# A change to a kernel

A Trainium2 kernel in raw Bass for eight cores. Each change is traced through the code before it is run; then its result is given, and at the end why.

## The inputs

From the reference program:

~~~python
D_MODEL = 1024
BATCH = 8
SEQ = 2048
DEPTH = 1
DEC_BATCH = 16
DEC_SEQ = 64
PAST_LEN = 4096
CHUNK = 64
D_MIX = D_MODEL
D_SSM = D_MIX // 2
SSM_GROUP = 16
N_SSM_GROUPS = D_SSM // SSM_GROUP
SSM_STATE = 64
D_ATT = D_MIX - D_SSM
N_HEADS = 4
HEAD_DIM = D_ATT // (2 * N_HEADS)
V_DIM = 2 * HEAD_DIM
D_IN = D_SSM + 3 * D_ATT
N_MEM = 256
N_MEM_HEADS = 4
MEM_HEAD_DIM = D_MODEL // N_MEM_HEADS
D_FF = 2816
Q_BLOCK = 128
EPS = 1e-6
F32 = jnp.float32
def setup_inputs(seed: int = 0) -> dict:
    key = jax.random.key(seed)
    keys = iter(jax.random.split(key, 48))
    def nrm(shape, scale=1.0):
        return scale * jax.random.normal(next(keys), shape, F32)
    def gain(shape):
        return 1.0 + nrm(shape, 0.02)
    G, P, H = N_SSM_GROUPS, SSM_STATE, SSM_GROUP
    n_idx = jnp.arange(P, dtype=F32)
    inp = {}
    inp["x_prompt"] = nrm((BATCH, SEQ, D_MODEL))
    inp["x_sample"] = nrm((DEC_BATCH, DEC_SEQ, D_MODEL))
    inp["cache_attn_k"] = nrm((DEPTH, DEC_BATCH, PAST_LEN, N_HEADS, 2 * HEAD_DIM))
    inp["cache_attn_v"] = nrm((DEPTH, DEC_BATCH, PAST_LEN, N_HEADS, V_DIM))
    inp["state_s5_re"] = nrm((DEPTH, DEC_BATCH, G, P), 0.5)
    inp["state_s5_im"] = nrm((DEPTH, DEC_BATCH, G, P), 0.5)
    inp["cache_mem_k"] = nrm((DEPTH, DEC_BATCH, N_MEM, N_MEM_HEADS, MEM_HEAD_DIM))
    inp["cache_mem_v"] = nrm((DEPTH, DEC_BATCH, N_MEM, N_MEM_HEADS, MEM_HEAD_DIM))
    inp["mem_prompt"] = nrm((BATCH, N_MEM, D_MODEL))
    inp["g_ffn1"] = gain((DEPTH, D_MODEL))
    inp["w_ffn1_gu"] = nrm((DEPTH, D_MODEL, 2 * D_FF), D_MODEL ** -0.5)
    inp["w_ffn1_d"] = nrm((DEPTH, D_FF, D_MODEL), D_FF ** -0.5)
    inp["g_mix"] = gain((DEPTH, D_MODEL))
    inp["w_in"] = nrm((DEPTH, D_MODEL, D_IN), D_MODEL ** -0.5)
    inp["ssm_a_re"] = -0.5 + nrm((DEPTH, G, P), 0.01)
    inp["ssm_a_im"] = math.pi * n_idx + nrm((DEPTH, G, P), 0.01)
    inp["ssm_log_dt"] = jax.random.uniform(next(keys), (DEPTH, G), F32, math.log(1e-3), math.log(1e-1))
    inp["ssm_b_re"] = nrm((DEPTH, G, P, H), (2 * H) ** -0.5)
    inp["ssm_b_im"] = nrm((DEPTH, G, P, H), (2 * H) ** -0.5)
    inp["ssm_c_re"] = nrm((DEPTH, G, H, P), (2 * P) ** -0.5)
    inp["ssm_c_im"] = nrm((DEPTH, G, H, P), (2 * P) ** -0.5)
    inp["ssm_d"] = nrm((DEPTH, D_SSM))
    inp["w_glu"] = nrm((DEPTH, D_SSM, D_SSM), D_SSM ** -0.5)
    inp["b_glu"] = nrm((DEPTH, D_SSM), 0.01)
    inp["lambda_q"] = nrm((DEPTH, 2, HEAD_DIM), 0.1)
    inp["lambda_k"] = nrm((DEPTH, 2, HEAD_DIM), 0.1)
    inp["g_subln"] = gain((DEPTH, V_DIM))
    inp["w_out"] = nrm((DEPTH, D_MIX, D_MODEL), D_MIX ** -0.5)
    inp["g_mem"] = gain((DEPTH, D_MODEL))
    inp["g_cross"] = gain((DEPTH, D_MODEL))
    inp["w_cq"] = nrm((DEPTH, D_MODEL, D_MODEL), D_MODEL ** -0.5)
    inp["w_ck"] = nrm((DEPTH, D_MODEL, D_MODEL), D_MODEL ** -0.5)
    inp["w_cv"] = nrm((DEPTH, D_MODEL, D_MODEL), D_MODEL ** -0.5)
    inp["w_co"] = nrm((DEPTH, D_MODEL, D_MODEL), D_MODEL ** -0.5)
    inp["g_ffn2"] = gain((DEPTH, D_MODEL))
    inp["w_ffn2_gu"] = nrm((DEPTH, D_MODEL, 2 * D_FF), D_MODEL ** -0.5)
    inp["w_ffn2_d"] = nrm((DEPTH, D_FF, D_MODEL), D_FF ** -0.5)
    inp["g_final"] = gain((D_MODEL,))
    return inp
~~~

## The kernel

This version passes the check below. Parts that the changes do not touch are left out, as marked.

~~~python
import math
from contextlib import ExitStack
import numpy as np
import concourse.bass as bass
import concourse.mybir as mybir
from concourse.bass_utils import run_bass_kernel_spmd
F32 = mybir.dt.float32
BF16 = mybir.dt.bfloat16
I32 = mybir.dt.int32
AF = mybir.ActivationFunctionType
ALU = mybir.AluOpType
NCORES = 8
D = 1024
KC = 8
TP = 2048
TS = 128
T = TP + TS
DFF = 2816
NHC = 22
# ... lines 20 to 22 left out
TB = [(0, 512), (512, 1024), (1024, 1536), (1536, 2048), (2048, 2176)]
# ... lines 24 to 27 left out
SBS = [(0, 1024), (1024, T)]
# ... lines 29 to 42 left out
        self.name, self.sem, self.step = name, sem, step
# ... lines 44 to 47 left out
    def up(self, key):
        assert key not in self.count, (self.name, key)
        self.n += self.step
        self.count[key] = self.n
        return self.step
    def wait_ge(self, e, key):
        v = self.step if self.counted is None else self.counted[key]
        if self.past.get(e.engine, 0) < v:
            e.wait_ge(self.sem, v)
            self.past[e.engine] = v
ENGINE_SIGNALS = [
    "const_pool", "const_dve",
    "x_tr", "x_put_dve", "x_put_act",
# ... lines 61 to 67 stand in the diff
    "a_acc", "a_sacc", "a_d", "a_sd", "a_fold", "a_sod", "a_ssq", "a_rate", "a_y", "a_ytr", "a_yput",
    "c_mtr", "c_mput_dve", "c_mput_act", "c_kmm", "c_kput", "c_tmm", "c_tput", "c_vput",
# ... lines 70 to 81 left out
class Kernel:
    def __init__(self, counted):
# ... lines 84 to 106 left out
        self.alz = scratch("alz", (1, 2048), BF16)
# ... lines 108 to 110 left out
        self.G = {}
        for nm in ENGINE_SIGNALS:
            self.G[nm] = Sig(nm, es.enter_context(nc.semaphore(nm)), 1, counted and counted[nm])
        for nm in DMA_SIGNALS:
            self.G[nm] = Sig(nm, es.enter_context(nc.semaphore(nm)), 16, counted and counted[nm])
        self.pp = [es.enter_context(nc.psum_tensor("pp%d" % i, [128, 1024], F32)) for i in range(4)]
        self.ps = [self.pp[i // 2][:, i % 2 * 512:i % 2 * 512 + 512] for i in range(8)]
# ... lines 118 to 143 left out
    def at(self, name, word, n, dtype=F32):
        size = 4 if dtype == F32 else 2
        assert word % 4 == 0 and word * 4 + n * size <= 212848, (name, word, n)
        return self.nc.alloc_sbuf_tensor_at(name, [128, n], dtype, offset=SBUF_BASE + 4 * word)
    def place(self):
        at = self.at
# ... lines 150 to 154 left out
        self.eps = at("eps", 432, 2)
# ... lines 156 to 162 left out
        self.wd = [at("wd%d" % i, 39744 + 5632 * i, NHC * 512, BF16) for i in range(2)]
        self.sq = [at("sq%d" % i, 51008 + 256 * i, 512, BF16) for i in range(2)]
# ... lines 165 to 173 stand in the diff
        self.sh0 = at("s5h0", 52960, 64)
        self.sg0 = at("s5g0", 53024, 64)
# ... lines 176 to 182 stand in the diff
        self.xt1 = at("s5xt1", 43968, 1024)
# ... lines 184 to 196 stand in the diff
        self.gs = [at("s5gs%d" % i, 51648 + 128 * i, 128) for i in range(2)]
        self.outs = at("s5outs", 51904, 96)
        self.yt = [at("s5yt%d" % i, (17344, 45504)[i], 272) for i in range(2)]
        self.yg = [at("s5yg%d" % i, 46016 + 1088 * i, T, BF16) for i in range(4)]
        self.ost = at("s5ost", 43968, 768)
        self.ygT = at("ygT", 3584, 4 * T, BF16)
# ... lines 203 to 215 stand in the diff
        self.k_ib = at("k_ib", 48576, 64)
# ... lines 217 to 226 left out
        self.vtc = [at("vtc%d" % i, (28608, 2496)[i], 2064, BF16) for i in range(2)]
# ... lines 228 to 255 left out
        self.oc = at("ocT", 26048, KC * T, BF16)
# ... lines 257 to 262 left out
    def h(self, kc, c0, c1):
# ... lines 264 to 269 stand in the diff
    def raw(self, t, p0, npart, off, dims, step=1):
        if isinstance(t, bass.AP):
            row, off, t = t.ap[0][0], t.offset + off, t.tensor
        else:
            row = t.shape[1]
        return bass.AP(tensor=t, offset=p0 * row + off, ap=[[step * row, npart]] + [list(d) for d in dims])
# ... lines 276 to 337 left out
        G = self.G
# ... lines 339 to 342 left out
        G = self.G
        G["const_dve"].wait_ge(e, "idb")
        G["d_gc"].wait_ge(e, len(NORMS) - 1)
        e.transpose(self.ps[6][:, 0:48], self.grow[0:48, :], self.idf[0:48, 0:48]).then_inc(G["s_tr"].sem, G["s_tr"].up("gains"))
    def dve_gains(self, e):
        G = self.G
# ... lines 349 to 352 left out
        G = self.G
# ... lines 354 to 356 left out
        G = self.G
# ... lines 358 to 372 left out
        G = self.G
# ... lines 374 to 388 left out
        G = self.G
        g, k = self.x_signal(i)
        g.wait_ge(e, k)
        before = i - 1 if i >= 5 else i - 2 if 2 <= i < 4 else None
# ... lines 393 to 404 left out
        G = self.G
# ... lines 406 to 409 left out
        G = self.G
# ... lines 411 to 414 left out
        G = self.G
# ... lines 416 to 429 left out
        G = self.G
        c0, c1 = TB[b]
# ... lines 432 to 443 left out
    def dve_norm_x(self, e, b):
        G = self.G
        c0, c1 = TB[b]
        G["x_put_act"].wait_ge(e, 4 * b + 3)
# ... lines 448 to 461 stand in the diff
            elif self.act_norm_before is not None and not own:
                G["n_mm"].wait_ge(e, (self.act_norm_before, 6 + kc))
            e.activation(out=self.norm_sq(key, kc)[:, 0:w], in_=src(kc), func=AF.Square
                         ).then_inc(G["n_sq"].sem, G["n_sq"].up((key, kc)))
# ... lines 466 to 478 stand in the diff
    pe_norm_before = None
    def pe_norm(self, e, key, w):
        G = self.G
        G["const_dve"].wait_ge(e, "idb")
        if self.pe_norm_before is not None:
            G["n_ln"].wait_ge(e, self.pe_norm_before)
        for kc in range(KC):
            G["n_sq"].wait_ge(e, (key, kc))
            e.matmul(self.ps[7][:, 0:w], lhsT=self.onesb[:, :], rhs=self.norm_sq(key, kc)[:, 0:w], start=kc == 0,
                     stop=kc == KC - 1).then_inc(G["n_mm"].sem, G["n_mm"].up((key, kc)))
        self.pe_norm_before = key
    def dve_norm(self, e, key, norm, src, dst, w):
# ... lines 491 to 497 stand in the diff
        G = self.G
        G["n_rs"].wait_ge(e, key)
        x = e.scalar_tensor_tensor(out=dst, in0=src, scalar=self.gain(norm, kc), in1=self.rs[:, 0:512], op0=ALU.mult, op1=ALU.mult)
        if kc == KC - 1:
            x.then_inc(G["n_xn"].sem, G["n_xn"].up(key))
    def ffn_blocks(self, si):
        s0, s1 = SBS[si]
# ... lines 505 to 519 left out
        G = self.G
# ... lines 521 to 524 left out
        for si in range(2):
# ... lines 526 to 560 left out
    def pe_ffn(self, e, f):
        G = self.G
        ring = []
        for si in range(2):
            s0, s1 = SBS[si]
            nc_ = s1 - s0
            for n, (hc, b, c0, c1) in enumerate(self.ffn_pairs(f, si)):
# ... lines 568 to 586 left out
                m.then_inc(G["f_up"].sem, G["f_up"].up((f, si, hc, b)))
# ... lines 588 to 597 left out
            G["f_mul"].wait_ge(e, ring[-1])
# ... lines 599 to 603 left out
            for n, (half, b, c0, c1, oc) in enumerate(downs):
                w, o = c1 - c0, oc % 4
                pt = self.ps[4 + n % 2]
                wv = self.wd[half][:, :].rearrange("p (h n) -> p h n", n=512)
                G["d_wdB" if half else "d_wdA"].wait_ge(e, f)
                if n >= 2:
                    G["f_res"].wait_ge(e, (f, si, downs[n - 2][1], downs[n - 2][4]))
                elif si == 1:
                    G["f_res"].wait_ge(e, (f, 0, 1, 7))
                for hc in range(NHC):
                    m = e.matmul(pt[:, 0:w], lhsT=wv[:, hc, o * 128:(o + 1) * 128],
                                 rhs=self.fm(self.h1, hc, c0 - s0, c1 - s0, nc_), start=hc == 0, stop=hc == NHC - 1)
                m.then_inc(G["f_down"].sem, G["f_down"].up((f, si, half, b, oc)))
# ... lines 617 to 622 stand in the diff
        G = self.G
        ring = []
# ... lines 625 to 628 left out
        for si in range(2):
            for n, (hc, b, c0, c1) in enumerate(self.ffn_pairs(f, si)):
# ... lines 631 to 633 left out
                if len(ring) >= 2:
                    G["f_mul"].wait_ge(e, ring[-2])
# ... lines 636 to 640 left out
                if f == 1 and si == 0:
# ... lines 642 to 645 left out
                    if n == 2:
                        self.act_norm_rate(e, ("f", 1, 1), 512)
            if si == 0:
                if f == 1:
                    G["x_put_dve"].wait_ge(e, 16)
# ... lines 651 to 656 stand in the diff
            b, c0, c1 = self.ffn_blocks(1)[n // 4 - 1]
            self.dve_norm(e, ("f", f, b), "g_ffn%d" % f, lambda kc: self.h(kc, c0, c1),
                          lambda kc: self.fm(self.xn, kc, c0 - s0, c1 - s0, s1 - s0), c1 - c0)
    def dve_ffn(self, e, f):
        G = self.G
        small = self.dve_s5_small(e) if f == 1 else iter(())
        steps = 0
        ring = 0
        for si in range(2):
            s0, s1 = SBS[si]
            for n, (hc, b, c0, c1) in enumerate(self.ffn_pairs(f, si)):
# ... lines 668 to 670 left out
                if f == 1 and si == 0 and n == 20:
                    G["d_alibi"].wait_ge(e, "all")
                G["f_up"].wait_ge(e, (f, si, hc, b))
# ... lines 674 to 686 left out
            if si == 0:
# ... lines 688 to 690 left out
                G["f_up"].wait_ge(e, (f, 0, NHC - 1, 1))
            for n, (half, b, c0, c1, oc) in enumerate(self.ffn_downs(si)):
                G["f_down"].wait_ge(e, (f, si, half, b, oc))
                e.scalar_tensor_tensor(out=self.h(oc, c0, c1), in0=self.ps[4 + n % 2][:, 0:c1 - c0], scalar=0.5,
                                       in1=self.h(oc, c0, c1), op0=ALU.mult, op1=ALU.add
# ... lines 696 to 769 stand in the diff
        self.pe_s5_in_sample(e)
        self.pe_s5_in(e, 1)
        self.pe_kv(e)
        self.pe_s5_out(e)
# ... lines 774 to 781 stand in the diff
        self.act_mix_pass(e, "k", True)
# ... lines 783 to 797 stand in the diff
            if qd == 0:
# ... lines 799 to 801 left out
    def kv_tiles(self):
        tiles = [(128 * i, 128, self.okp[128 * i:128 * i + 128, :], self.ovp[128 * i:128 * i + 128, :])
# ... lines 804 to 807 left out
    def pe_kv(self, e):
        G = self.G
        G["d_wi1"].wait_ge(e, 3)
        G["m_put_act"].wait_ge(e, ("q", 3, 2048))
        for n, (ti, which, col0, nt, dk, dv) in enumerate(self.kv_tiles()):
# ... lines 813 to 816 left out
            wv = self.wi[which][:, :].rearrange("p (k n) -> p k n", n=512)
# ... lines 818 to 824 stand in the diff
        G = self.G
        G["d_t0"].wait_ge(e, 7)
        for n, (ti, which, col0, nt, dk, dv) in enumerate(self.kv_tiles()):
            G["kv_mm"].wait_ge(e, n)
# ... lines 829 to 834 left out
    def sp_kv(self, e):
        G = self.G
        for n, (ti, which, col0, nt, dk, dv) in enumerate(self.kv_tiles()):
            G["kv_put"].wait_ge(e, n)
            g = G["d_kv%d" % (n % 3)]
            e.dma_start(out=dv if which else dk, in_=self.kvst[n % 3][0:nt, :]).then_inc(g.sem, g.up(n))
    def pool_kv(self, e):
        G = self.G
        for n, (ti, which, col0, nt, dk, dv) in enumerate(self.kv_tiles()):
            if which == 1:
# ... lines 845 to 847 left out
                if ti == 16:
                    G["s_outs"].wait_ge(e, "sample")
                    for s in range(2):
                        e.memset(self.raw(self.vts[s], 0, 64, 0, [[258, 2], [257, 2]]), 1.0)
                if ti < 16:
                    dst = self.raw(self.vtok, 0, 128, ti * 516 + 1, [[258, 2], [1, 256]])
                else:
                    dst = self.raw(self.vts[ti - 16], 0, 64, 1, [[258, 2], [1, 256]])
                e.tensor_copy(out=dst, in_=self.kvst[n % 3][0:nt, :].rearrange("p (a c) -> p a c", a=2)).then_inc(G["kv_tok"].sem, G["kv_tok"].up(n))
    def sp_spill(self, e, si):
        G = self.G
        G["f_res"].wait_ge(e, (1, si, [1, 4][si], 7))
        s0, s1 = SBS[si]
        g = G["d_spill"]
        for half in range(2):
            cols = self.raw(self.hT, 0, 128, 4 * half * T + s0, [[T, 4], [1, s1 - s0]])
            dst = self.hsc.rearrange("p (k t) -> p k t", t=T)[:, 4 * half:4 * half + 4, s0:s1]
            e.dma_start(out=dst, in_=cols).then_inc(g.sem, g.up((si, half)))
    def sp_reload(self, e):
        G = self.G
# ... lines 868 to 874 left out
    def slot(self, nm):
# ... lines 876 to 880 left out
    def RP(self, part, power, n=1):
        i = 16 - power
        return self.rp[:, 272 * part + 16 * i:272 * part + 16 * (i + n)]
    def sp_s5_small(self, e):
        G, W = self.G, self.W
# ... lines 886 to 891 left out
        src = bass.AP(tensor=W["ssm_log_dt"].tensor, offset=0, ap=[[0, 128], [1, 32]])
        e.dma_start(out=self.dtraw[:, :], in_=src).then_inc(g.sem, g.up(4))
        src = bass.AP(tensor=W["ssm_d"].tensor, offset=0, ap=[[16, 32], [0, 8], [1, 16]])
        e.dma_start(out=self.prm[32:64, 0:128].rearrange("p (t c) -> p t c", c=16), in_=src).then_inc(g.sem, g.up(5))
# ... lines 896 to 898 left out
    def sp_s5_bc(self, e):
        G, W = self.G, self.W
        G["f_down"].wait_ge(e, (1, 1, 1, 4, 7))
        g = G["d_b"]
        for i, src in enumerate((W["ssm_b_re"], W["ssm_b_im"])):
            e.dma_start(out=self.braw[:, 256 * i:256 * i + 256].rearrange("p (r c) -> p r c", c=16),
                        in_=src.rearrange("(r p) c -> p r c", p=128)).then_inc(g.sem, g.up(i))
        g = G["d_crw"]
        n = 0
        for ri, src in enumerate((W["ssm_c_re"], W["ssm_c_im"])):
            for dup in range(2):
                e.dma_start(out=self.raw(self.crw, 0, 128, ri * 128 + dup * 64, [[256, 4], [1, 64]]),
                            in_=src.rearrange("(q r) p -> r q p", r=128)).then_inc(g.sem, g.up(n))
# ... lines 912 to 924 stand in the diff
            src = bass.AP(tensor=self.usc.tensor, offset=place * 272, ap=[[T, 16], [16 * T, 32], [1, 272]])
            e.dma_start(out=self.U[16 * place:16 * place + 16, :].rearrange("p (g c) -> p g c", c=272), in_=src
# ... lines 927 to 933 stand in the diff
        for s in range(8):
            w = 16 * (8 - s)
            e.dma_start(out=self.raw(self.T0, 16 * s, 16, 16 * s, [[128, 32], [1, w]]),
                        in_=self.raw(self.krow, 0, 16, 0, [[128, 32], [1, w]])).then_inc(g.sem, g.up(s))
    def sp_s5_y(self, e):
        G = self.G
        for qd in range(4):
            G["s_gelu"].wait_ge(e, 8 * qd + 7)
            g = G["d_ys%d" % qd]
            for t in range(8):
                dst = bass.AP(tensor=self.ysc.tensor, offset=qd * 128 * T + t * 272, ap=[[T, 16], [16 * T, 8], [1, 272]])
                e.dma_start(out=dst, in_=self.yg[qd][16 * t:16 * t + 16, :].rearrange("p (g c) -> p g c", c=272)
                            ).then_inc(g.sem, g.up(t))
        for qd in range(4):
            G["d_ys%d" % qd].wait_ge(e, 7)
            if qd == 0:
                G["s_ymm"].wait_ge(e, 31)
            g = G["d_yb"]
            e.dma_start(out=self.ygT[:, qd * T:(qd + 1) * T], in_=self.ysc[qd * 128:(qd + 1) * 128, :]).then_inc(g.sem, g.up(qd))
    def sp_s5_last(self, e):
        G = self.G
# ... lines 955 to 957 left out
        for ri in range(2):
# ... lines 959 to 963 left out
        G = self.G
# ... lines 965 to 970 left out
        e.transpose(self.ps[4][:, 0:70], self.prm[0:70, 0:128], self.idf[0:70, 0:70]).then_inc(G["s_tr"].sem, G["s_tr"].up("prm"))
    def act_s5_small(self, e, n):
        G = self.G
# ... lines 974 to 977 left out
            x.then_inc(G["s_a"].sem, G["s_a"].up("dt"))
# ... lines 979 to 985 left out
    def dve_s5_small(self, e):
        G = self.G
        S, RP, H0 = self.S, self.RP, self.H0
        sv = G["s_v"]
        step = [0]
        def done(ins):
            step[0] += 1
            ins.then_inc(sv.sem, sv.up(step[0]))
            sv.wait_ge(e, step[0])
# ... lines 995 to 1014 left out
        done(e.tensor_copy(out=self.lam[:, 0:2], in_=pr[:, 68:70]))
        e.tensor_copy(out=S("ar"), in_=pr[:, 0:16])
        done(e.tensor_copy(out=S("ai"), in_=pr[:, 16:32]))
        self.dve_lambda(e)
        e.tensor_copy(out=self.sh0[:, 0:32], in_=pt[:, 32:64])
        done(e.tensor_copy(out=self.sh0[:, 32:64], in_=pt[:, 64:96]))
# ... lines 1021 to 1027 left out
        for what, shift in (("rs", 0.0), ("rc", math.pi / 2.0)):
# ... lines 1029 to 1061 left out
        for k in range(4):
            wr, wi, r16 = (S("cos"), S("sin"), S("rho")) if k == 0 else (S("wr"), S("wi"), S("r16"))
# ... lines 1064 to 1069 left out
            done(e.scalar_tensor_tensor(out=S("wi"), in0=wr, scalar=2.0, in1=wi, op0=ALU.mult, op1=ALU.mult))
# ... lines 1071 to 1073 left out
        done(e.tensor_scalar(out=S("nr"), in0=RP(0, 1), scalar1=-1.0, scalar2=None, op0=ALU.add))
# ... lines 1075 to 1081 left out
        done(e.reciprocal(out=S("den"), in_=S("den")))
# ... lines 1083 to 1096 left out
    def pool_s5_rotations(self, e):
        G = self.G
# ... lines 1099 to 1106 stand in the diff
            step[0] += 1
        def grid(off, m):
# ... lines 1109 to 1114 left out
        e.tensor_copy(out=self.wpow[:, 16:32], in_=self.S("wi")).then_inc(sp.sem, sp.up("wi"))
        sp.wait_ge(e, "wi")
        t1, t2 = self.et[0], self.et[1]
        for j in range(7):
            m = 1 << j
            wr, wi = wide(32 * j, m), wide(32 * j + 16, m)
# ... lines 1121 to 1129 left out
            if j < 6:
                cr, ci = self.wpow[:, 32 * j:32 * j + 16], self.wpow[:, 32 * j + 16:32 * j + 32]
                nr, ni = self.wpow[:, 32 * j + 32:32 * j + 48], self.wpow[:, 32 * j + 48:32 * j + 64]
# ... lines 1133 to 1140 left out
        G = self.G
        G["d_crw"].wait_ge(e, 3)
        for qd in range(4):
# ... lines 1144 to 1146 left out
        t.then_inc(G["s_tr"].sem, G["s_tr"].up("c"))
    def dve_s5_c(self, e):
        G = self.G
        G["s_tr"].wait_ge(e, "c")
        for qd in range(4):
# ... lines 1152 to 1155 left out
        x.then_inc(G["s_c"].sem, G["s_c"].up(0))
    def x_block(self, d, ri):
        return self.X[:, (d * 2 + ri) * 2048:(d * 2 + ri + 1) * 2048]
    def dve_s5_tables(self, e):
        G = self.G
        sx = G["s_x"]
        step = [0]
        def done(ins):
            step[0] += 1
            ins.then_inc(sx.sem, sx.up(step[0]))
            return step[0]
        def tt(out, a, b, op):
            return done(e.tensor_tensor(out=out, in0=a, in1=b, op=op))
        def after(n):
            sx.wait_ge(e, n)
        S = self.S
# ... lines 1172 to 1177 left out
        G["s_v"].wait_ge(e, "small")
# ... lines 1179 to 1181 left out
        after(tt(v3(u2), v3(bi), wide("ci"), ALU.mult))
        after(tt(bb[0], u1, u2, ALU.subtract))
        tt(v3(u1), v3(bi), wide("cr"), ALU.mult)
# ... lines 1185 to 1191 stand in the diff
                    return self.raw(self.bb, 0, 128, ri * 256 + half * 128, [[16, 8], [0, 8], [1, 16]])
                def k3(ri):
                    return self.raw(self.rp, 0, 128, ri * 272 + (9 - 8 * d) * 16 + half * 8, [[1, 8], [16, 8], [0, 16]])
# ... lines 1195 to 1202 left out
                after(tt(t3(t2), b3(1), k3(0), ALU.mult))
                after(tt(x3(1), t3(t1), t3(t2), ALU.add))
# ... lines 1205 to 1214 stand in the diff
        for qd in range(4):
            for part in range(2):
                i0, ni = 1 + part * 8, 8
# ... lines 1218 to 1224 stand in the diff
                    return self.raw(self.Out, 0, 128, ri * 4352 + qd * 4 * 272 + i0 * 16, [[272, 4], [16, ni], [1, 16]])
                tt(t3(t1), c3(0), k3(0), ALU.mult)
                after(tt(t3(t2), c3(1), k3(1), ALU.mult))
# ... lines 1228 to 1230 left out
                after(n)
# ... lines 1232 to 1238 stand in the diff
        for what in ("k", "t"):
# ... lines 1240 to 1242 left out
    def act_s5_tables(self, e):
        G = self.G
        G["d_spill"].wait_ge(e, (1, 1))
        G["n_xn"].wait_ge(e, ("m", 2048))
        for what in ("g", "k", "t"):
# ... lines 1248 to 1250 left out
    def s5_table_put(self, e, what, k, on_act):
        G = self.G
        G["s_tmm"].wait_ge(e, (what, k))
        pt = self.ps[4 + k % 4]
        g = G["s_tput_act" if on_act else "s_tput_dve"]
        if what == "g":
            qd, d = k // 2, k % 2
            dst = self.raw(self.GT, 0, 128, qd * 2048 + d * 1024, [[1, 1024]])
            src = pt[:, :].bitcast(BF16)
        elif what == "k":
            dst = self.raw(self.krow, 0, 16, k // 2 * 1024 + k % 2 * 128, [[256, 4], [1, 128]])
            src = pt[0:16, :].rearrange("p (j c) -> p j c", j=4)
        else:
            dst = self.raw(self.T1, 0, 128, k // 2 * 1024 + k % 2 * 128, [[256, 4], [1, 128]])
            src = pt[:, :].rearrange("p (j c) -> p j c", j=4)
        if on_act:
            e.activation(out=dst, in_=src, func=AF.Copy).then_inc(g.sem, g.up((what, k)))
        else:
            e.tensor_copy(out=dst, in_=src).then_inc(g.sem, g.up((what, k)))
# ... lines 1270 to 1275 left out
    def pe_s5_tables(self, e):
        G = self.G
        done = {}
        order = []
        for what in ("g", "k", "t"):
# ... lines 1281 to 1283 left out
        for i, (what, k) in enumerate(order):
# ... lines 1285 to 1297 left out
                t.then_inc(G["s_tmm"].sem, G["s_tmm"].up((what, k)))
# ... lines 1299 to 1309 left out
            t.then_inc(G["s_tmm"].sem, G["s_tmm"].up((what, k)))
# ... lines 1311 to 1314 left out
        G = self.G
# ... lines 1316 to 1328 left out
        m.then_inc(G["s_gmm"].sem, G["s_gmm"].up(qd))
    def pe_s5_in_sample(self, e):
        G = self.G
# ... lines 1332 to 1340 left out
        m.then_inc(G["s_gmm"].sem, G["s_gmm"].up("sample"))
    def hp_cols(self, ri, pr, k0, n, p0=0, npart=128):
# ... lines 1343 to 1364 left out
        G = self.G
# ... lines 1366 to 1392 left out
        for ri, op in ((0, ALU.subtract), (1, ALU.add)):
# ... lines 1394 to 1406 left out
        G = self.G
# ... lines 1408 to 1419 left out
        for ri in range(2):
# ... lines 1421 to 1438 left out
        G = self.G
        sz = G["s_z"]
        for ri in range(2):
# ... lines 1442 to 1451 left out
        x.then_inc(G["s_outs"].sem, G["s_outs"].up("sample"))
    def pe_s5_out(self, e):
        G = self.G
        G["s_outs"].wait_ge(e, "sample")
        for ri in range(2):
# ... lines 1457 to 1477 left out
            m.then_inc(G["s_ymm"].sem, G["s_ymm"].up(g))
    def dve_s5_out(self, e):
        G = self.G
# ... lines 1481 to 1487 left out
        G = self.G
# ... lines 1489 to 1499 left out
        G = self.G
# ... lines 1501 to 1504 left out
        G = self.G
# ... lines 1506 to 1508 left out
        wv = self.wglu[:, :].rearrange("p (k n) -> p k n", n=512)
# ... lines 1510 to 1518 left out
        G = self.G
# ... lines 1520 to 1526 left out
        G = self.G
# ... lines 1528 to 1531 left out
        oc, t = n // 8, n % 8
        G["s_gate"].wait_ge(e, n)
        dst = self.raw(self.yssT, 0, 128, oc * T + t, [[8, 2], [16, 136]])
        src = self.ygT[:, n * 272:(n + 1) * 272].rearrange("p (j k) -> p j k", j=2)
# ... lines 1536 to 1546 left out
        G = self.G
# ... lines 1548 to 1557 left out
        wv = w.rearrange("(k p) n -> p k n", p=128)
# ... lines 1559 to 1569 left out
        G = self.G
# ... lines 1571 to 1577 left out
        tiles = self.proj_tiles(which)
        for n, (oc, bi) in enumerate(tiles):
# ... lines 1580 to 1597 left out
        G = self.G
        for n, (oc, bi) in enumerate(self.proj_tiles(which)):
# ... lines 1600 to 1660 left out
        G = self.G
# ... lines 1662 to 1677 left out
        G = self.G
# ... lines 1679 to 1686 left out
        G = self.G
        a = self.stg
        def done(ins, key):
            ins.then_inc(G["a_rows"].sem, G["a_rows"].up(key))
            G["a_rows"].wait_ge(e, key)
# ... lines 1692 to 1707 left out
        done(e.tensor_scalar(out=self.k_neg[:, :], in0=self.k_rel[:, 0:64], scalar1=-1.0, scalar2=None, op0=ALU.mult), "neg")
        for h in range(4):
            e.memset(self.k_corr[64:128, h * 128:h * 128 + 64], -240000.0)
        done(e.tensor_tensor(out=self.k_dist[:, :], in0=self.k_rel[:, 0:64], in1=self.k_neg[:, :], op=ALU.max), "abs")
        done(e.tensor_tensor(out=self.k_dist[:, :], in0=self.k_ib[:, :], in1=self.k_dist[:, :], op=ALU.subtract), "dist")
# ... lines 1713 to 1715 left out
        done(e.tensor_scalar(out=self.k_gain[0:1, :], in0=self.k_gain[0:1, :], scalar1=1.0 - LAM_INIT, scalar2=None, op0=ALU.mult), "all")
    def pool_alibi_out(self, e):
        G = self.G
# ... lines 1719 to 1730 left out
        dst = bass.AP(tensor=self.alq.tensor, offset=3 * 2048, ap=[[1, 1], [8192, 4], [1, 2048]])
        e.dma_start(out=dst, in_=self.raw(a, 0, 1, 6144, [[2048, 4], [1, 2048]])).then_inc(g.sem, g.up("tiles"))
        e.dma_start(out=self.alz.rearrange("o (k c) -> o k c", c=128), in_=self.raw(self.k_zero, 0, 1, 0, [[0, 16], [1, 128]])
                    ).then_inc(g.sem, g.up("all"))
# ... lines 1735 to 1740 left out
        G = self.G
# ... lines 1742 to 1744 left out
        zero = bass.AP(tensor=self.alz.tensor, offset=0, ap=[[0, 60], [0, 2], [1, 2048]])
# ... lines 1746 to 1750 left out
        G = self.G
# ... lines 1752 to 1759 left out
        src = bass.AP(tensor=self.cgain.tensor, offset=0, ap=[[0, 128], [1, 128]])
        e.dma_start(out=self.gB[:, :], in_=src).then_inc(g.sem, g.up(4))
    def sp_variants(self, e, h):
        G = self.G
# ... lines 1764 to 1783 left out
    def dve_lam(self, e):
        G = self.G
# ... lines 1786 to 1791 left out
        e.tensor_copy(out=lt[64:128, 7:8], in_=lt[64:128, 5:6]).then_inc(G["a_c"].sem, G["a_c"].up("all"))
    def pe_lambda(self, e):
        G = self.G
# ... lines 1795 to 1799 left out
        G = self.G
# ... lines 1801 to 1805 left out
        G = self.G
        lt = self.lam
        e.tensor_tensor(out=lt[:, 2:3], in0=lt[:, 0:1], in1=lt[:, 1:2], op=ALU.mult).then_inc(G["a_lam"].sem, G["a_lam"].up(0))
    def pool_attn(self, e):
        G = self.G
        order = self.slots()
# ... lines 1812 to 1830 stand in the diff
                G["a_ones"].wait_ge(e, n)
            g = G["d_cv%d" % b]
            e.dma_start(out=self.raw(self.vtc[b], 0, 128, 1, [[258, 8], [1, 256]]),
# ... lines 1834 to 1836 left out
    def pe_attn(self, e):
        G = self.G
# ... lines 1839 to 1842 left out
        before = []
# ... lines 1844 to 1857 left out
    def pe_seven(self, e, seven, sig, key):
        if seven:
            before = seven[-1]
# ... lines 1861 to 1865 left out
        G = self.G
# ... lines 1867 to 1875 left out
        G = self.G
# ... lines 1877 to 1910 left out
        G = self.G
# ... lines 1912 to 1945 left out
        G = self.G
# ... lines 1947 to 1952 left out
        G = self.G
# ... lines 1954 to 1964 left out
        G = self.G
# ... lines 1966 to 1992 left out
        G = self.G
# ... lines 1994 to 1997 left out
        G = self.G
# ... lines 1999 to 2026 left out
        G = self.G
# ... lines 2028 to 2039 left out
        G = self.G
# ... lines 2041 to 2046 left out
        G = self.G
# ... lines 2048 to 2070 left out
        G = self.G
# ... lines 2072 to 2081 left out
        G = self.G
# ... lines 2083 to 2102 left out
        G = self.G
# ... lines 2104 to 2113 left out
        G = self.G
# ... lines 2115 to 2532 left out
~~~

## The check

Each version is built for the chip and then run in the instruction-level simulator with its race detector on. The run must end, and the outputs must be finite and agree with the reference within bounds. A version can fail by a data race, a semaphore race, a deadlock, NaN or inf, wrong values, a read of memory that it has not written, or a refusal by the build. The simulator fills memory that was never written with NaN and refuses most reads of bytes that still belong to an earlier tile.

## Change 1, to the kernel above

~~~diff
--- before.py
+++ after.py
@@ -61,7 +61,7 @@
     "n_sq", "n_mm", "n_ln", "n_rs", "n_xn",
     "f_gate", "f_up", "f_silu", "f_mul", "f_down", "f_res",
     "m_mm", "m_put_dve", "m_put_act", "kv_mm", "kv_put", "kv_tok",
-    "s_tr", "s_v", "s_a", "s_e", "s_c", "s_x", "s_tzero", "s_tmm", "s_tput_act", "s_tput_dve", "s_gmm", "s_z", "s_outs",
+    "s_tr", "s_v", "s_a", "s_e", "s_c", "s_x", "s_tmm", "s_tput_act", "s_tput_dve", "s_gmm", "s_z", "s_outs",
     "s_otr", "s_ost", "s_ymm", "s_yd", "s_gelu", "s_glumm", "s_gate", "s_ygate",
     "p_mm", "p_res",
     "a_stg", "a_rows", "a_ones", "a_c", "a_lam", "a_lmm", "a_lact", "a_qz", "a_ktr", "a_kput", "a_sc", "a_ex", "a_pv",
@@ -165,9 +165,13 @@
         self.rs = at("rs", 51520, 512)
         self.xstg = [at("xstg%d" % i, 40256 + 1024 * i, 1024) for i in range(8)]
         self.sq8 = [[at("sq8_%d_%d" % (b, kc), 448 + kc * T + 1536 + 256 * b, 512, BF16) for kc in range(KC)] for b in range(2)]
-        self.xnm = at("xnm", 17856, KC * T, BF16)
+        self.xnm = [at("xnm%d" % i, 17856 + 4096 * i, KC * w, BF16) for i, w in enumerate((1024, 1152))]
+        self.wu_in = at("wi_u", 35136, 4096, BF16)
+        self.sqm = [at("sqm%d" % kc, 39360 + 256 * kc, 512, BF16) for kc in range(16)]
+        self.sql = at("sql", 43456, 1024, BF16)
+        self.rsm = at("rsm", 32192, 512)
         self.wi = [at("wi%d" % i, 26560 + 2048 * i, 4096, BF16) for i in range(2)]
-        self.uD = at("uD", 35008, 4 * T, BF16)
+        self.uD = at("uD", 30656, 4 * T, BF16)
         self.rp = at("s5rp", 52032, 544)
         self.prm = at("s5prm", 52032, 384)
         self.ssm = at("s5small", 52576, 384)
@@ -176,7 +180,7 @@
         self.dcolB = at("s5d", 53088, 32)
         self.bglu = at("bglu", 53200, 8)
         self.dtraw = at("s5dt", 52416, 32)
-        self.crw = at("s5crw", 30656, 1024)
+        self.crw = at("s5crw", 44992, 1024)
         self.cT = at("s5cT", 43456, 512)
         self.braw = at("s5braw", 43968, 512)
         self.bb = at("s5bb", 50112, 512)
@@ -184,13 +188,12 @@
         self.xt2 = at("s5xt2", 44992, 1024)
         self.X = at("s5X", 39360, 8192, BF16)
         self.krow = at("s5krow", 43968, 4096, BF16)
-        self.up = at("s5up", 17344, 512)
         self.GT = at("s5GT", 448, 8192, BF16)
         self.Out = at("s5Out", 4544, 8704, BF16)
         self.T0 = at("s5T0", 8896, 4096, BF16)
         self.T1 = at("s5T1", 10944, 4096, BF16)
         self.U = at("s5U", 12992, 4 * T, BF16)
-        self.et = [at("s5et%d" % i, 8896 + 1024 * i, 1024) for i in range(2)]
+        self.et = [at("s5et%d" % i, 37184 + 1024 * i, 1024) for i in range(2)]
         self.E = at("s5E", 46016, 4096)
         self.wpow = at("s5wpow", 50624, 224)
         self.rt = [at("s5rt%d" % i, o, 512) for i, o in enumerate((50624, 51136, 45504, 50112))]
@@ -203,13 +206,13 @@
         self.wglu = at("wglu", 7936, 2048, BF16)
         self.gate = at("gate", 11008, 4 * T, BF16)
         self.yssT = at("yssT", 46016, 4 * T, BF16)
-        self.qT = at("qT", 30656, 4 * T, BF16)
-        self.kT = at("kT", 35008, 4 * T, BF16)
+        self.qT = at("qT", 35008, 4 * T, BF16)
+        self.kT = at("kT", 30656, 4 * T, BF16)
         self.vtok = at("vtok", 39360, 16 * 516, BF16)
         self.vts = [at("vts%d" % i, 51136 + 264 * i, 516, BF16) for i in range(2)]
         self.kvst = [at("kvst%d" % i, 43968 + 512 * i, 512) for i in range(3)]
         self.pwt = [at("pw%d" % i, o, 2048, BF16) for i, o in enumerate((17856, 18880, 19904, 20928))]
-        self.yaT = self.qT
+        self.yaT = self.kT
         self.stg = at("alstg", 27968, 14336, BF16)
         self.vb = [at("vb%d" % i, 17856 + 4096 * i, 8192, BF16) for i in range(2)]
         self.k_rel = at("k_rel", 48448, 128)
@@ -264,6 +267,10 @@
         return self.hT[:, kc * T + c0:kc * T + c1]
     def fm(self, t, kc, c0, c1, ncols=T):
         return t[:, kc * ncols + c0:kc * ncols + c1]
+    def xm(self, kc, c0, c1):
+        i = c0 // 1024 if c0 < 2048 else 1
+        s0, s1 = SBS[i]
+        return self.fm(self.xnm[i], kc, c0 - s0, c1 - s0, s1 - s0)
     def gain(self, norm, kc):
         i = NORMS.index(norm) * 8 + kc
         return self.gains[:, i:i + 1]
@@ -448,14 +455,21 @@
         G["x_put_dve"].wait_ge(e, 4 * b + 3)
         self.dve_norm(e, ("f", 1, b), "g_ffn1", lambda kc: self.h(kc, c0, c1),
                       lambda kc: self.fm(self.xn, kc, c0, c1, SBS[0][1]), c1 - c0)
+    OWN = {("f", 1, 0), ("f", 1, 1), ("m", 1024), ("m", 1536), ("m", 2048)}
     def norm_sq(self, key, kc):
-        return self.sq8[key[2]][kc] if key in (("f", 1, 0), ("f", 1, 1)) else self.sq[kc % 2]
+        if key[0] == "f" and key in self.OWN:
+            return self.sq8[key[2]][kc]
+        if key in self.OWN:
+            return self.sqm[kc + 8 * (key[1] == 1536)] if key[1] < 2048 else self.sql[:, 128 * kc:128 * kc + 128]
+        return self.sq[kc % 2]
+    def norm_rs(self, key):
+        return self.rsm if key == ("m", 1536) else self.rs
     def act_norm(self, e, key, src, w):
         self.act_norm_squares(e, key, src, w)
         self.act_norm_rate(e, key, w)
     def act_norm_squares(self, e, key, src, w):
         G = self.G
-        own = key in (("f", 1, 0), ("f", 1, 1))
+        own = key in self.OWN
         for kc in range(KC):
             if kc >= 2 and not own:
                 G["n_mm"].wait_ge(e, (key, kc - 2))
@@ -466,13 +480,15 @@
     def act_norm_rate(self, e, key, w):
         G = self.G
         G["n_mm"].wait_ge(e, (key, 7))
-        if self.act_norm_before is not None:
-            G["n_xn"].wait_ge(e, self.act_norm_before)
+        rs = self.norm_rs(key)
+        before = ("m", 1024) if key == ("m", 2048) else self.act_norm_before
+        if before is not None and rs is self.rs:
+            G["n_xn"].wait_ge(e, before)
         G["const_dve"].wait_ge(e, "set")
-        e.activation(out=self.rs[:, 0:w], in_=self.ps[7][:, 0:w], func=AF.Ln, bias=self.eps[:, 0:1],
+        e.activation(out=rs[:, 0:w], in_=self.ps[7][:, 0:w], func=AF.Ln, bias=self.eps[:, 0:1],
                      scale=1.0 / D).then_inc(G["n_ln"].sem, G["n_ln"].up(key))
         G["n_ln"].wait_ge(e, key)
-        e.activation(out=self.rs[:, 0:w], in_=self.rs[:, 0:w], func=AF.Exp, scale=-0.5
+        e.activation(out=rs[:, 0:w], in_=rs[:, 0:w], func=AF.Exp, scale=-0.5
                      ).then_inc(G["n_rs"].sem, G["n_rs"].up(key))
         self.act_norm_before = key
     act_norm_before = None
@@ -491,7 +507,7 @@
         G = self.G
         G["n_rs"].wait_ge(e, key)
         for kc in range(KC):
-            e.scalar_tensor_tensor(out=dst(kc), in0=src(kc), scalar=self.gain(norm, kc), in1=self.rs[:, 0:w],
+            e.scalar_tensor_tensor(out=dst(kc), in0=src(kc), scalar=self.gain(norm, kc), in1=self.norm_rs(key)[:, 0:w],
                                    op0=ALU.mult, op1=ALU.mult).then_inc(G["n_xn"].sem, G["n_xn"].up((key, kc)))
         G["n_xn"].count[key] = G["n_xn"].n
     def dve_norm_part(self, e, key, norm, kc, src, dst):
@@ -617,6 +633,8 @@
                 if si == 0 and n in (2, 6, 10):
                     nb, n0, n1 = self.ffn_blocks(1)[n // 4]
                     self.pe_norm(e, ("f", f, nb), n1 - n0)
+                if f == 1 and si == 1 and n in (2, 6):
+                    self.pe_norm(e, ("m", 512 * (n // 4)), 512)
                 for i in self.y_after(f, si, n):
                     self.pe_y(e, i)
     def act_ffn(self, e, f):
@@ -651,6 +669,10 @@
                     G["x_put_act"].wait_ge(e, 16)
                 for (b, c0, c1) in self.ffn_blocks(1):
                     self.act_norm(e, ("f", f, b), lambda kc: self.h(kc, c0, c1), c1 - c0)
+        if f == 1:
+            G["f_res"].wait_ge(e, (1, 0, 1, 7))
+            for (c0, c1) in TB[:2]:
+                self.act_norm(e, ("m", c0), lambda kc: self.h(kc, c0, c1), c1 - c0)
     def dve_ffn_norm(self, e, f, n):
         if n in (4, 8, 12):
             s0, s1 = SBS[1]
@@ -696,74 +718,91 @@
                                        ).then_inc(G["f_res"].sem, G["f_res"].up((f, si, b, oc)))
                 if si == 0:
                     self.dve_ffn_norm(e, f, n)
+                if f == 1 and si == 1 and n in (4, 8):
+                    self.dve_mix_norm(e, *TB[n // 4 - 1])
                 for i in self.y_after(f, si, n):
                     self.dve_y(e, i)
-    def mix_tiles(self):
+    def mix_tiles(self, what):
+        if what == "u":
+            return [(oc, c0, c1) for oc in range(4) for (c0, c1) in TB[:2]] + [(oc, c0, c1) for (c0, c1) in TB[2:] for oc in range(4)]
         return [(oc, c0, c1) for oc in range(4) for (c0, c1) in TB]
     def pool_win(self, e, slot, colblk):
         win = self.W["w_in"].rearrange("(k p) n -> p k n", p=128)
         g = self.G["d_wi%d" % slot]
-        e.dma_start(out=self.wi[slot][:, :].rearrange("p (k n) -> p k n", n=512),
+        e.dma_start(out=self.mix_w(colblk)[:, :].rearrange("p (k n) -> p k n", n=512),
                     in_=win[:, :, colblk * 512:(colblk + 1) * 512]).then_inc(g.sem, g.up(colblk))
+    def mix_w(self, colblk):
+        return self.wu_in if colblk == 0 else self.wi[colblk % 2]
     def pool_mix(self, e):
         G = self.G
+        G["f_up"].wait_ge(e, (1, 1, NHC - 1, 4))
+        self.pool_win(e, 0, 0)
         G["f_down"].wait_ge(e, (1, 1, 1, 4, 7))
-        self.pool_win(e, 0, 0)
         self.pool_win(e, 1, 1)
+        G["m_mm"].wait_ge(e, ("u", 0, 0))
+        self.pool_win(e, 0, 2)
         self.pool_s5_rotations(e)
-        G["m_mm"].wait_ge(e, ("u", 3, 2048))
-        self.pool_win(e, 0, 2)
         G["m_mm"].wait_ge(e, ("q", 3, 2048))
         self.pool_win(e, 1, 3)
     def pe_mix_pass(self, e, what, slot, colblk):
         G = self.G
         G["d_wi%d" % slot].wait_ge(e, colblk)
-        tiles = self.mix_tiles()
-        wv = self.wi[slot][:, :].rearrange("p (k n) -> p k n", n=512)
+        tiles = self.mix_tiles(what)
+        wv = self.mix_w(colblk)[:, :].rearrange("p (k n) -> p k n", n=512)
+        ring = 4 if what == "u" else 2
         for n, (oc, c0, c1) in enumerate(tiles):
             w = c1 - c0
             G["n_xn"].wait_ge(e, ("m", c0))
-            if n >= 2:
-                G["m_put_act" if n % 2 or what != "u" else "m_put_dve"].wait_ge(e, (what, tiles[n - 2][0], tiles[n - 2][1]))
+            if n >= ring:
+                G["m_put_act" if what != "u" or self.u_on_act(n - ring) else "m_put_dve"].wait_ge(
+                    e, (what, tiles[n - ring][0], tiles[n - ring][1]))
             for kc in range(KC):
                 m = e.matmul(self.mix_bank(what, n)[:, 0:w], lhsT=wv[:, kc, oc * 128:(oc + 1) * 128],
-                             rhs=self.fm(self.xnm, kc, c0, c1), start=kc == 0, stop=kc == KC - 1)
+                             rhs=self.xm(kc, c0, c1), start=kc == 0, stop=kc == KC - 1)
             m.then_inc(G["m_mm"].sem, G["m_mm"].up((what, oc, c0)))
+            if what == "u" and n in (2, 5, 7):
+                n0, n1 = TB[{2: 2, 5: 3, 7: 4}[n]]
+                self.pe_norm(e, ("m", n0), n1 - n0)
     def mix_dst(self, what, oc, c0, c1):
         w = c1 - c0
         if what == "u":
             return self.raw(self.uD, 0, 128, oc * T + c0 // 16, [[272, 8], [136, 2], [1, w // 16]])
         return self.fm(self.qT if what == "q" else self.kT, oc, c0, c1)
     def mix_bank(self, what, n):
-        return self.ps[(2 if what == "q" else 0) + n % 2]
+        return self.ps[n % 4 if what == "u" else (2 if what == "q" else 0) + n % 2]
+    def u_on_act(self, n):
+        return n >= 8 and n % 2 == 1
     def mix_src(self, what, n, w):
         if what == "u":
             return self.raw(self.mix_bank(what, n), 0, 128, 0, [[1, 8], [8, 2], [16, w // 16]])
         return self.mix_bank(what, n)[:, 0:w]
-    def dve_mix_pass(self, e, what):
-        G = self.G
-        for n, (oc, c0, c1) in enumerate(self.mix_tiles()):
-            if n % 2 == 0:
+    def dve_mix_u(self, e, n0, n1):
+        G = self.G
+        what = "u"
+        for n, (oc, c0, c1) in enumerate(self.mix_tiles(what)):
+            if n0 <= n < n1 and not self.u_on_act(n):
                 G["m_mm"].wait_ge(e, (what, oc, c0))
                 e.tensor_copy(out=self.mix_dst(what, oc, c0, c1), in_=self.mix_src(what, n, c1 - c0)
                               ).then_inc(G["m_put_dve"].sem, G["m_put_dve"].up((what, oc, c0)))
     def act_mix_pass(self, e, what, both):
         G = self.G
-        for n, (oc, c0, c1) in enumerate(self.mix_tiles()):
-            if both or n % 2 == 1:
+        for n, (oc, c0, c1) in enumerate(self.mix_tiles(what)):
+            if both or self.u_on_act(n):
                 G["m_mm"].wait_ge(e, (what, oc, c0))
+                if what == "q" and oc == 1 and c0 == 0:
+                    G["n_xn"].wait_ge(e, ("m", 1536))
+                if what == "q" and oc == 2 and c0 == 0:
+                    G["s_e"].wait_ge(e, "all")
                 e.activation(out=self.mix_dst(what, oc, c0, c1), in_=self.mix_src(what, n, c1 - c0), func=AF.Copy
                              ).then_inc(G["m_put_act"].sem, G["m_put_act"].up((what, oc, c0)))
     def pe_mix(self, e):
         G = self.G
+        self.pe_mix_pass(e, "u", 0, 0)
         G["f_res"].wait_ge(e, (1, 1, 4, 7))
-        for (c0, c1) in TB:
-            self.pe_norm(e, ("m", c0), c1 - c0)
         self.pe_s5_c(e)
-        self.pe_mix_pass(e, "u", 0, 0)
+        G["m_put_act"].wait_ge(e, ("u", 3, 2048))
+        G["m_put_dve"].wait_ge(e, ("u", 2, 2048))
         self.pe_mix_pass(e, "q", 1, 1)
-        G["m_put_act"].wait_ge(e, ("u", 3, 2048))
-        G["m_put_dve"].wait_ge(e, ("u", 3, 1536))
         self.pe_mix_pass(e, "k", 0, 2)
         self.pe_s5_tables(e)
         self.pe_s5_in(e, 0)
@@ -774,8 +813,13 @@
     def act_mix(self, e):
         G = self.G
         G["f_res"].wait_ge(e, (1, 1, 4, 7))
-        for (c0, c1) in TB:
-            self.act_norm(e, ("m", c0), lambda kc: self.h(kc, c0, c1), c1 - c0)
+        h = lambda c0, c1: lambda kc: self.h(kc, c0, c1)
+        self.act_norm_squares(e, ("m", 1024), h(1024, 1536), 512)
+        self.act_norm_squares(e, ("m", 1536), h(1536, 2048), 512)
+        self.act_norm_rate(e, ("m", 1024), 512)
+        self.act_norm_squares(e, ("m", 2048), h(2048, T), 128)
+        self.act_norm_rate(e, ("m", 1536), 512)
+        self.act_norm_rate(e, ("m", 2048), 128)
         self.act_mix_pass(e, "u", False)
         self.act_mix_pass(e, "q", True)
         G["d_us"].wait_ge(e, 3)
@@ -783,15 +827,19 @@
         self.act_s5_tables(e)
         self.act_kv(e)
         self.act_s5_out(e)
+    def dve_mix_norm(self, e, c0, c1):
+        self.dve_norm(e, ("m", c0), "g_mix", lambda kc: self.h(kc, c0, c1), lambda kc: self.xm(kc, c0, c1), c1 - c0)
     def dve_mix(self, e):
         G = self.G
         self.dve_lam(e)
-        G["f_down"].wait_ge(e, (1, 1, 1, 4, 7))
-        for (c0, c1) in TB:
-            self.dve_norm(e, ("m", c0), "g_mix", lambda kc: self.h(kc, c0, c1),
-                          lambda kc: self.fm(self.xnm, kc, c0, c1), c1 - c0)
+        self.dve_mix_u(e, 0, 4)
+        self.dve_mix_norm(e, 1024, 1536)
+        self.dve_mix_u(e, 4, 8)
+        self.dve_mix_norm(e, 1536, 2048)
+        self.dve_mix_u(e, 8, 12)
+        self.dve_mix_norm(e, 2048, T)
+        self.dve_mix_u(e, 12, 20)
         self.dve_s5_c(e)
-        self.dve_mix_pass(e, "u")
         self.dve_s5_tables(e)
         for qd in range(4):
             self.dve_s5_scan(e, qd)
@@ -818,7 +866,7 @@
             if n >= 2:
                 G["kv_put"].wait_ge(e, n - 2)
             for kc in range(KC):
-                m = e.matmul(self.ps[2 + n % 2][0:nt, :], lhsT=self.fm(self.xnm, kc, col0, col0 + nt), rhs=wv[:, kc, :],
+                m = e.matmul(self.ps[2 + n % 2][0:nt, :], lhsT=self.xm(kc, col0, col0 + nt), rhs=wv[:, kc, :],
                              start=kc == 0, stop=kc == KC - 1)
             m.then_inc(G["kv_mm"].sem, G["kv_mm"].up(n))
     def act_kv(self, e):
@@ -912,13 +960,16 @@
                 n += 1
     def sp_s5_u(self, e):
         G = self.G
+        G["m_put_act"].wait_ge(e, ("u", 3, 2048))
+        G["m_put_dve"].wait_ge(e, ("u", 2, 2048))
         for qd in range(4):
-            G["m_put_act"].wait_ge(e, ("u", 3, 2048) if qd == 3 else ("u", qd, 1536 if qd % 2 == 0 else 2048))
-            G["m_put_dve"].wait_ge(e, ("u", qd, 2048 if qd % 2 == 0 else 1536))
             g = G["d_us"]
             e.dma_start(out=self.usc[qd * 128:(qd + 1) * 128, :], in_=self.uD[:, qd * T:(qd + 1) * T]).then_inc(g.sem, g.up(qd))
         G["d_spill"].wait_ge(e, (1, 1))
         G["n_xn"].wait_ge(e, ("m", 2048))
+        G["d_alibi"].wait_ge(e, "all")
+        zero = bass.AP(tensor=self.alz.tensor, offset=0, ap=[[0, 128], [0, 2], [1, 2048]])
+        e.dma_start(out=self.T0[:, :].rearrange("p (a c) -> p a c", c=2048), in_=zero).then_inc(G["d_t0"].sem, G["d_t0"].up("zero"))
         G["d_us"].wait_ge(e, 3)
         g = G["d_ub"]
         for place in range(8):
@@ -927,7 +978,7 @@
                         ).then_inc(g.sem, g.up(place))
     def sp_s5_t0(self, e):
         G = self.G
-        G["s_tzero"].wait_ge(e, "t0")
+        G["d_t0"].wait_ge(e, "zero")
         G["s_tput_act"].wait_ge(e, ("k", 7))
         G["s_tput_dve"].wait_ge(e, ("k", 6))
         g = G["d_t0"]
@@ -1099,8 +1150,6 @@
         sp = G["s_e"]
         step = [0]
         G["s_v"].wait_ge(e, "small")
-        G["d_spill"].wait_ge(e, (1, 1))
-        G["n_xn"].wait_ge(e, ("m", 2048))
         def tt(out, a, b, op):
             e.tensor_tensor(out=out, in0=a, in1=b, op=op).then_inc(sp.sem, sp.up(step[0]))
             sp.wait_ge(e, step[0])
@@ -1185,7 +1234,7 @@
         after(tt(v3(u2), v3(br), wide("ci"), ALU.mult))
         after(tt(bb[1], u1, u2, ALU.add))
         t1, t2 = self.xt1, self.xt2
-        G["m_put_dve"].wait_ge(e, ("u", 3, 1536))
+        G["m_put_dve"].wait_ge(e, ("u", 2, 2048))
         for d in range(2):
             for half in range(2):
                 def b3(ri):
@@ -1205,10 +1254,6 @@
             sx.count[("x", d)] = sx.n
         G["d_spill"].wait_ge(e, (1, 1))
         G["n_xn"].wait_ge(e, ("m", 2048))
-        for k in range(1, 17):
-            for part in range(2):
-                x = e.tensor_copy(out=self.up[:, part * 256 + (k - 1) * 16:part * 256 + k * 16], in_=self.RP(part, k))
-        after(done(x))
         first = [self.raw(self.Out, 0, 128, ri * 4352, [[272, 16], [1, 16]]) for ri in range(2)]
         done(e.tensor_copy(out=first[0], in_=v3(self.cT[:, 0:256])))
         done(e.tensor_scalar(out=first[1], in0=v3(self.cT[:, 256:512]), scalar1=-1.0, scalar2=None, op0=ALU.mult))
@@ -1218,7 +1263,7 @@
                 def c3(ri):
                     return self.raw(self.cT, 0, 128, ri * 256 + qd * 64, [[16, 4], [0, ni], [1, 16]])
                 def k3(ri):
-                    return self.raw(self.up, 0, 128, ri * 256 + (i0 - 1) * 16 + qd * 4, [[1, 4], [16, ni], [0, 16]])
+                    return self.raw(self.rp, 0, 128, ri * 272 + i0 * 16 + qd * 4, [[1, 4], [16, ni], [0, 16]])
                 def t3(t):
                     return t[:, 0:64 * ni].rearrange("p (r i h) -> p r i h", i=ni, h=16)
                 def o3(ri):
@@ -1232,7 +1277,6 @@
                 after(done(e.scalar_tensor_tensor(out=o3(1), in0=t3(t1), scalar=-1.0, in1=t3(t2), op0=ALU.mult, op1=ALU.subtract)))
         sx.count["out"] = sx.n
         G["s_e"].wait_ge(e, "all")
-        e.memset(self.T0[:, :], 0.0).then_inc(G["s_tzero"].sem, G["s_tzero"].up("t0"))
         for k in range(8):
             if k % 2 == 0:
                 self.s5_table_put(e, "g", k, 0)
@@ -1812,19 +1856,19 @@
         for n in range(16):
             s, hp, c = n // 8, n // 4 % 2, n % 4
             b = n % 2
-            if n < 2:
-                if n == 0:
-                    G["kv_mm"].wait_ge(e, 35)
-                else:
-                    G["s_ymm"].wait_ge(e, 31)
-                e.memset(self.raw(self.vtc[b], 0, 128, 0, [[258, 8], [257, 2]]), 1.0).then_inc(G["a_ones"].sem, G["a_ones"].up(n))
-            else:
+            if n == 0:
+                G["kv_mm"].wait_ge(e, 35)
+            elif n >= 2:
                 G["a_ktr"].wait_ge(e, (n - 2, 1))
             cols = slice(hp * 256, hp * 256 + 256)
             rows = slice(c * 1024, c * 1024 + 1024)
             g = G["d_ck%d" % b]
             e.dma_start(out=self.ktok[b][:, :].rearrange("p (t c) -> p t c", c=256),
                         in_=self.ck[s, rows, cols].rearrange("(t p) c -> p t c", p=128)).then_inc(g.sem, g.up(n))
+            if n < 2:
+                if n == 1:
+                    G["s_ymm"].wait_ge(e, 31)
+                e.memset(self.raw(self.vtc[b], 0, 128, 0, [[258, 8], [257, 2]]), 1.0).then_inc(G["a_ones"].sem, G["a_ones"].up(n))
             if n >= 2:
                 G["a_pv"].wait_ge(e, order.index(("s", (n - 2) // 8, (n - 2) // 4 % 2, (n - 2) % 4, 1, 1)))
             else:
~~~

### Trace

1. The diff, in order.
   - `s_tzero` is dropped from the signals.
   - `xnm` becomes `xnm0`/`xnm1`. `wu_in`, `sqm`, `sql` and `rsm` are new. `uD` moves to word 30656, `crw` to 44992, `et` to 37184. `up` goes. `qT` and `kT` swap places, and `yaT` becomes `kT`.
   - `xm` picks the half of `xnm`. `OWN`, `norm_sq` and `norm_rs` choose squares and rate buffers, and `act_norm_rate` gets a new wait rule.
   - The norms ("m", 0) and ("m", 512) go into FFN1's second half, on PE (bank 7), ACT and DVE.
   - The u pass gets a new tile order, a ring of four banks 0 to 3, its norms interleaved, and puts split between DVE and ACT.
   - `pool_mix` and `pe_mix` are reordered. T0 is zeroed by a DMA. The tables read `rp` in place of `up`. `pool_attn` moves its memset behind the ktok DMA.

2. Space, in words of 4 bytes per partition. `xnm0` is 8\*1024 bf16 = 4096 words, 17856..21952. `xnm1` is 4608 words, 21952..26560. `wi0` and `wi1` are 26560..30656. `uD` is 4\*2176 bf16 = 4352 words, 30656..35008. `wu_in` is 35136..37184, `et` 37184..39232, `sqm` 39360..43456, `sql` 43456..43968. `rsm` is 512 fp32 words, 32192..32704, so it lies wholly inside `uD`. Everything is far below the limit in `at`.

3. Do the early norms write `xnm0` while FFN1 still reads it? `dve_mix_norm` at n = 4 and 8 follows DVE's waits on every `f_up` of si = 1. The addresses of `xn` and `h1` are in left-out lines. The down matmuls read only `h1`; whether `h1` avoids 17856..21952 cannot be seen. This stays open but is not counted.

4. Are the early squares ordered? ACT waits `f_res (1, 0, 1, 7)`, the last residual of the first half, before reading h for columns 0..1024. PE waits each `n_sq`; ACT waits `n_mm` two back for the shared `sq`. `act_norm_rate` waits `n_xn` of the previous key before refilling `rs`. That closes it.

5. Does the u weight load hold together? Block 0 goes to `wu_in` after the last `f_up`. Block 2 into `wi0` on the same semaphore comes after `m_mm ("u", 0, 0)`, which PE issues after waiting for block 0. So 16 is complete before the rise to 32 begins. `wi1` waits for the last `f_down`. `et` is first written after the same `m_mm`, and q's oc = 2, which starts at 35008 + 2176 = 37184, waits `s_e "all"`. These close.

6. The u tiles run: n = 0 (0, 0), 1 (0, 512), 2 (1, 0), 3 (1, 512), 4 (2, 0) up to 7 (3, 512); then n = 8..11 for c0 = 1024, 12..15 for 1536 and 16..19 for 2048. DVE puts all of 0..7; from 8 on the odd n go to ACT. PE at n waits for the put of n - 4. The three norms are placed after n = 2, 5 and 7. PE's n = 8 waits `n_xn ("m", 1024)`, which DVE reaches after putting 0..3; these need nothing from n = 8. No cycle appears.

7. Where do the puts of oc = 1 land? `mix_dst` gives `oc * T + c0 // 16` with steps 272 and 136. For n = 2 the base is 2176 elements, and block 7 (3\*272 + 136 = 952) covers elements 3128..3159. `rsm` starts (32192 - 30656)\*2 = 3072 elements into `uD` and ends at 4096. So n = 2 writes inside `rsm`; n = 3 does too, at 3160..3191.

8. Is the write of `rsm` ordered with those puts? ACT runs `act_norm_rate(e, ("m", 1536), 512)`: its Ln writes `rsm` after `G["n_mm"].wait_ge(e, (key, 7))`. PE issues that norm after tile n = 5, whose ring wait is the put of n = 1. DVE's put of n = 2 is first awaited by PE at n = 6, and that of n = 3 at n = 7, both behind the norm. The skipped branch `rs is self.rs` gives `rsm` no `n_xn` wait. Earlier ACT waits are `f_res (1, 1, 4, 7)` and `n_xn ("m", 512)`, both before DVE's puts. The rate of 1024 waits `n_mm`, issued after n = 2's matmuls, not its put.

9. Could the engines order this themselves? DVE and ACT are separate instruction streams, and the Trainium skill's architecture overview says engines synchronize only through semaphores. So ACT's Ln and DVE's puts of n = 2 and 3 are unordered writes to the same bytes.

10. The read side. DVE reads `rsm` in `dve_mix_norm(e, 1536, 2048)`, after its puts of 4..7. ACT's put of n = 9, tile (1, 1024), writes block 7 from 3128 + 64 = 3192, again inside `rsm`. ACT waits `m_mm` for it; PE's n = 9 waits the put of n = 5 and `n_xn ("m", 1024)`; ACT's rate of 2048 also waits only ("m", 1024). Nothing makes ACT wait for `n_xn ("m", 1536)`. The only such wait is in the q pass, at oc = 1, where `qT` now lies at 36096..37184, away from `rsm`. This is a second race.

11. Even in a lucky order the data suffers: puts of n = 2 and 3 done before the Ln are overwritten by the rate, and `sp_s5_u` later sends that `uD` to `usc`. The values would then be wrong as well.

12. The remaining places, briefly. T0's zero DMA increments `d_t0` once, and `sp_s5_t0` waits "zero" before the eight band loads. It waits `n_xn ("m", 2048)` and `d_spill` first, as the old memset did. `k3` on `rp` with offset `i0 * 16` and step +16 must read powers i0 upward, but `RP` stores power p at 16\*(16 - p), so `rp` is laid out descending. Offset `i0 * 16` holds power 16 - i0. Does that disagree with `up`, which held power k at (k - 1)\*16? For i0 = 1 the old read began at power 1; the new one begins at power 15. On these printed lines the Out table also gets reversed powers, unless the order of `Out` is adapted in left-out lines; `o3` is unchanged. That too would be wrong values, found only at the end of a run.

13. Weighing. The `rsm`/`uD` overlap is unordered in the code for every schedule and is met in the u pass, before any output is compared. The reversed powers would show only in the comparison. The forecast is a data race, reported between ACT's rate write and DVE's put of oc = 1.

Verdict before the run: it fails with a data race (chance of passing: 3 in 100).

### Result

The version read memory that it had not written, or went out of bounds.

~~~text
RuntimeError: Attempt to read data for sbuf tensor rsm_108 (id: 71) accessed memory that's potentially conflicting with
  - uD_111 (line 147, 
~~~

## Trying a fix

Steps 7 to 10 found the refused read: `rsm`, words 32192 to 32704, lies inside `uD`, 30656 to 35008. The message is cut after `uD_111`. Step 12's fault in `k3` is mended too, by restoring `up`; the two shared `sq` buffers, idle by then, can hold the rate.

~~~diff
--- before.py
+++ after.py
@@ -170,5 +170,5 @@
         self.sqm = [at("sqm%d" % kc, 39360 + 256 * kc, 512, BF16) for kc in range(16)]
         self.sql = at("sql", 43456, 1024, BF16)
-        self.rsm = at("rsm", 32192, 512)
+        self.rsm = at("rsm", 51008, 512)
         self.wi = [at("wi%d" % i, 26560 + 2048 * i, 4096, BF16) for i in range(2)]
         self.uD = at("uD", 30656, 4 * T, BF16)
@@ -189,4 +189,5 @@
         self.X = at("s5X", 39360, 8192, BF16)
         self.krow = at("s5krow", 43968, 4096, BF16)
+        self.up = at("s5up", 17344, 512)
         self.GT = at("s5GT", 448, 8192, BF16)
         self.Out = at("s5Out", 4544, 8704, BF16)
@@ -1255,4 +1256,8 @@
         G["d_spill"].wait_ge(e, (1, 1))
         G["n_xn"].wait_ge(e, ("m", 2048))
+        for k in range(1, 17):
+            for part in range(2):
+                x = e.tensor_copy(out=self.up[:, part * 256 + (k - 1) * 16:part * 256 + k * 16], in_=self.RP(part, k))
+        after(done(x))
         first = [self.raw(self.Out, 0, 128, ri * 4352, [[272, 16], [1, 16]]) for ri in range(2)]
         done(e.tensor_copy(out=first[0], in_=v3(self.cT[:, 0:256])))
@@ -1264,5 +1269,5 @@
                     return self.raw(self.cT, 0, 128, ri * 256 + qd * 64, [[16, 4], [0, ni], [1, 16]])
                 def k3(ri):
-                    return self.raw(self.rp, 0, 128, ri * 272 + i0 * 16 + qd * 4, [[1, 4], [16, ni], [0, 16]])
+                    return self.raw(self.up, 0, 128, ri * 256 + (i0 - 1) * 16 + qd * 4, [[1, 4], [16, ni], [0, 16]])
                 def t3(t):
                     return t[:, 0:64 * ni].rearrange("p (r i h) -> p r i h", i=ni, h=16)
~~~

Words 51008 to 51520 hold `sq`, last read by PE for ("m", 512); ACT waits for that `n_mm` before it writes `rsm`. `wpow` ends at 50848 and `rs` starts at 51520, so nothing printed is live there. `up` lies between `U` and `xnm0`, behind the spill and norm waits, and gives powers 1 to 16 again. A left-out user of either place, or a hidden fault in the reordered passes, remains the risk; passing is likelier than not. Chance of passing: 77 in 100.

The patched version passed the check.

The pass confirms that the patched version keeps the rate clear of the u values; it was not run on a chip. The moved rate buffer cures the overlap. No run tested the restored `up` alone, though `RP` bears it out; it gives up the change's direct reads of `rp` and brings back 32 copies. One leftover can go: at q's oc = 1, the wait on `n_xn` ("m", 1536) protects no bytes of the rate buffer.

## Why change 1 failed

The check refuses most reads under one name of bytes that another name has taken since. Before the change every norm made with `act_norm_rate` used `rs`, apart from `uD`, and all but the first waited for the previous one's `n_xn`. A chip would be harmed too, in any order: puts of n = 2 and 3 made before the rate is written are overwritten by it, and puts made after it overwrite the rate before DVE reads it. Step 12's fault in `k3` is a second one, read from the printed lines and reported by no run: `RP` stores powers descending, so ascending reads need a negative step or a reordered copy, which `up` was.

The trace in hindsight. Steps 7 to 10 reached the overlap; step 13 chose the wrong class. It said "reported between ACT's rate write and DVE's put of oc = 1" as a race, without asking what a read of `rsm` meets once `uD` owns bytes in it. The check's own words, "refuses most reads of bytes that still belong to an earlier tile", apply to ACT's Exp or DVE's norm read if a put to `uD` landed on its bytes after the Ln, whether or not a semaphore orders the accesses. Which of them met the refusal is not named.

Step 3 is false where it says that the down matmuls read only `h1`: their `lhsT=wv` reads `wd`, at words 39744 to 51008, which is clear of `xnm0`.

Step 12's second fault follows from the printed `RP`: for i0 = 1 the failing offset 16 holds power 15. No run reached the comparison with that line in place, and the patched version passed with `up` restored.

To carry over. When a buffer is placed on words of another live buffer, follow each read of it under its own name: if the other name wrote those bytes since, the simulator refuses most such reads, whether or not the accesses are ordered.
